# A change to a kernel

A Trainium2 kernel in raw Bass for eight cores. Each change is traced through the code before it is run; then its result is given, and at the end why.

## The reference

~~~python
import jax, jax.numpy as jnp
from jax import lax
import numpy as np
D_MODEL = 1024
BATCH = 32
SEQ = 2048
DEPTH = 1
CHUNK = 64
EPS = 1e-6
D_FF = 4 * D_MODEL
SGU_BLOCK = 128
SGU_GROUPS = 8
SGU_WIDTH = D_MODEL
SGU_GDIM = SGU_WIDTH // SGU_GROUPS
SSM_INNER = 2 * D_MODEL
SSM_HEADDIM = 64
SSM_HEADS = SSM_INNER // SSM_HEADDIM
SSM_GROUPS = 8
SSM_HPG = SSM_HEADS // SSM_GROUPS
SSM_STATE = 128
SSM_CONV = 4
SSM_CONV_DIM = SSM_INNER + 2 * SSM_GROUPS * SSM_STATE
SSM_CHUNK = CHUNK
IN_WIDTHS = (SGU_WIDTH, SGU_WIDTH, SSM_INNER, SSM_CONV_DIM, SSM_HEADS, D_MODEL, D_MODEL)
IN_DIM = sum(IN_WIDTHS)
IN_SPLITS = [int(s) for s in np.cumsum(IN_WIDTHS)[:-1]]
kernel_name = "hybrid_gmlp_ssd_macaron_block"
def rmsnorm(x, g):
    xf = x.astype(jnp.float32)
    y = xf * lax.rsqrt(jnp.mean(xf * xf, axis=-1, keepdims=True) + EPS)
    return (y * g.astype(jnp.float32)).astype(x.dtype)
def layernorm(x, g, b):
    xf = x.astype(jnp.float32)
    mu = jnp.mean(xf, axis=-1, keepdims=True)
    var = jnp.mean(jnp.square(xf - mu), axis=-1, keepdims=True)
    y = (xf - mu) * lax.rsqrt(var + EPS)
    return (y * g.astype(jnp.float32) + b.astype(jnp.float32)).astype(x.dtype)
def swiglu(x, w_in, w_out):
    gate, up = jnp.split(x @ w_in, 2, axis=-1)
    return (jax.nn.silu(gate) * up) @ w_out
def sgu_branch(u, v, ln_g, ln_b, w_s, b_s):
    bsz, L, _ = v.shape
    nblk = L // SGU_BLOCK
    v = layernorm(v, ln_g, ln_b).reshape(bsz, nblk, SGU_BLOCK, SGU_GROUPS, SGU_GDIM)
    cidx = np.arange(SGU_BLOCK) // CHUNK
    mask = (cidx[None, :] <= cidx[:, None])
    w = w_s * jnp.asarray(mask, w_s.dtype)[None]
    f = jnp.einsum("gts,bnsgc->bntgc", w, v) + b_s.T[None, None, :, :, None]
    return u * f.reshape(bsz, L, SGU_WIDTH)
def ssd_scan(xdt, adt, bm, cm):
    bsz, L = xdt.shape[:2]
    nc = L // SSM_CHUNK
    Q = SSM_CHUNK
    x = xdt.reshape(bsz, nc, Q, SSM_GROUPS, SSM_HPG, SSM_HEADDIM)
    a = adt.reshape(bsz, nc, Q, SSM_GROUPS, SSM_HPG)
    b = bm.reshape(bsz, nc, Q, SSM_GROUPS, SSM_STATE)
    c = cm.reshape(bsz, nc, Q, SSM_GROUPS, SSM_STATE)
    a_cs = jnp.cumsum(a, axis=2)
    tri = np.tril(np.ones((Q, Q), dtype=bool))[:, :, None, None]
    seg = a_cs[:, :, :, None] - a_cs[:, :, None, :]
    decay = jnp.exp(jnp.where(tri, seg, -jnp.inf))
    cb = jnp.einsum("bctgn,bcsgn->bctsg", c, b)
    y_diag = jnp.einsum("bctsg,bctsgk,bcsgkp->bctgkp", cb, decay, x)
    decay_to_end = jnp.exp(a_cs[:, :, -1:] - a_cs)
    states = jnp.einsum("bclgn,bclgk,bclgkp->bcgkpn", b, decay_to_end, x)
    chunk_decay = jnp.exp(a_cs[:, :, -1])
    def step(s, inp):
        st, dec = inp
        return s * dec[..., None, None] + st, s
    s0 = jnp.zeros((bsz, SSM_GROUPS, SSM_HPG, SSM_HEADDIM, SSM_STATE), x.dtype)
    _, prev = lax.scan(step, s0, (jnp.moveaxis(states, 1, 0), jnp.moveaxis(chunk_decay, 1, 0)))
    prev = jnp.moveaxis(prev, 0, 1)
    y_off = jnp.einsum("bctgn,bcgkpn,bctgk->bctgkp", c, prev, jnp.exp(a_cs))
    return (y_diag + y_off).reshape(bsz, L, SSM_HEADS, SSM_HEADDIM)
def mamba2_branch(z, xbc, dt_raw, conv_w, conv_b, dt_bias, a_log, d_skip, norm_g):
    bsz, L, _ = xbc.shape
    xbc = lax.conv_general_dilated(
        xbc, conv_w[:, None, :], window_strides=(1,), padding=[(SSM_CONV - 1, 0)],
        dimension_numbers=("NWC", "WIO", "NWC"), feature_group_count=SSM_CONV_DIM) + conv_b
    xbc = jax.nn.silu(xbc)
    xs, bm, cm = jnp.split(xbc, [SSM_INNER, SSM_INNER + SSM_GROUPS * SSM_STATE], axis=-1)
    xs = xs.reshape(bsz, L, SSM_HEADS, SSM_HEADDIM)
    bm = bm.reshape(bsz, L, SSM_GROUPS, SSM_STATE).astype(jnp.float32)
    cm = cm.reshape(bsz, L, SSM_GROUPS, SSM_STATE).astype(jnp.float32)
    dt = jax.nn.softplus(dt_raw.astype(jnp.float32) + dt_bias.astype(jnp.float32))
    a = -jnp.exp(a_log.astype(jnp.float32))
    y = ssd_scan(xs.astype(jnp.float32) * dt[..., None], dt * a, bm, cm)
    y = y + xs.astype(jnp.float32) * d_skip.astype(jnp.float32)[:, None]
    yg = (y.reshape(bsz, L, SSM_INNER) * jax.nn.silu(z.astype(jnp.float32)))
    yg = yg.reshape(bsz, L, SSM_GROUPS, SSM_INNER // SSM_GROUPS)
    yg = yg * lax.rsqrt(jnp.mean(yg * yg, axis=-1, keepdims=True) + EPS)
    return (yg.reshape(bsz, L, SSM_INNER) * norm_g.astype(jnp.float32)).astype(z.dtype)
def setup_inputs(seed: int = 0) -> dict:
    key = jax.random.key(seed)
    ks = jax.random.split(key, 24)
    f32 = jnp.float32
    nrm = lambda k, shape, s: jax.random.normal(k, shape, f32) * s
    gain = lambda k, shape: 1.0 + 0.02 * jax.random.normal(k, shape, f32)
    dt = jnp.exp(jax.random.uniform(ks[13], (DEPTH, SSM_HEADS), f32, np.log(1e-3), np.log(1e-1)))
    return {
        "x": jax.random.normal(ks[0], (BATCH, SEQ, D_MODEL), f32),
        "ffn1_norm": gain(ks[1], (DEPTH, D_MODEL)),
        "ffn1_w_in": nrm(ks[2], (DEPTH, D_MODEL, 2 * D_FF), D_MODEL ** -0.5),
        "ffn1_w_out": nrm(ks[3], (DEPTH, D_FF, D_MODEL), D_FF ** -0.5),
        "mix_norm": gain(ks[4], (DEPTH, D_MODEL)),
        "w_in": nrm(ks[5], (DEPTH, D_MODEL, IN_DIM), D_MODEL ** -0.5),
        "sgu_ln_g": gain(ks[6], (DEPTH, SGU_WIDTH)),
        "sgu_ln_b": nrm(ks[7], (DEPTH, SGU_WIDTH), 0.02),
        "sgu_w_s": nrm(ks[8], (DEPTH, SGU_GROUPS, SGU_BLOCK, SGU_BLOCK), SGU_BLOCK ** -0.5),
        "sgu_b_s": gain(ks[9], (DEPTH, SGU_GROUPS, SGU_BLOCK)),
        "conv_w": nrm(ks[10], (DEPTH, SSM_CONV, SSM_CONV_DIM), SSM_CONV ** -0.5),
        "conv_b": nrm(ks[11], (DEPTH, SSM_CONV_DIM), 0.02),
        "dt_bias": dt + jnp.log(-jnp.expm1(-dt)),
        "a_log": jnp.log(jax.random.uniform(ks[12], (DEPTH, SSM_HEADS), f32, 1.0, 16.0)),
        "d_skip": gain(ks[14], (DEPTH, SSM_HEADS)),
        "ssm_norm": gain(ks[15], (DEPTH, SSM_INNER)),
        "w_a": nrm(ks[16], (DEPTH, SGU_WIDTH, D_MODEL), SGU_WIDTH ** -0.5),
        "w_b": nrm(ks[17], (DEPTH, SSM_INNER, D_MODEL), SSM_INNER ** -0.5),
        "w_o": nrm(ks[18], (DEPTH, D_MODEL, D_MODEL), D_MODEL ** -0.5),
        "ffn2_norm": gain(ks[19], (DEPTH, D_MODEL)),
        "ffn2_w_in": nrm(ks[20], (DEPTH, D_MODEL, 2 * D_FF), D_MODEL ** -0.5),
        "ffn2_w_out": nrm(ks[21], (DEPTH, D_FF, D_MODEL), D_FF ** -0.5),
        "final_norm": gain(ks[22], (D_MODEL,)),
    }
def reference(x, ffn1_norm, ffn1_w_in, ffn1_w_out, mix_norm, w_in, sgu_ln_g, sgu_ln_b,
              sgu_w_s, sgu_b_s, conv_w, conv_b, dt_bias, a_log, d_skip, ssm_norm,
              w_a, w_b, w_o, ffn2_norm, ffn2_w_in, ffn2_w_out, final_norm):
    h = x
    for l in range(DEPTH):
        h = h + 0.5 * swiglu(rmsnorm(h, ffn1_norm[l]), ffn1_w_in[l], ffn1_w_out[l])
        n = rmsnorm(h, mix_norm[l])
        u, v, z, xbc, dt_raw, g_a, g_b = jnp.split(n @ w_in[l], IN_SPLITS, axis=-1)
        y_a = sgu_branch(jax.nn.gelu(u, approximate=False), jax.nn.gelu(v, approximate=False),
                         sgu_ln_g[l], sgu_ln_b[l], sgu_w_s[l], sgu_b_s[l]) @ w_a[l]
        y_b = mamba2_branch(z, xbc, dt_raw, conv_w[l], conv_b[l], dt_bias[l], a_log[l],
                            d_skip[l], ssm_norm[l]) @ w_b[l]
        merged = jax.nn.sigmoid(g_a) * y_a + jax.nn.sigmoid(g_b) * y_b
        h = h + merged @ w_o[l]
        h = h + 0.5 * swiglu(rmsnorm(h, ffn2_norm[l]), ffn2_w_in[l], ffn2_w_out[l])
    return rmsnorm(h, final_norm)
~~~

## The kernel

This version passes the check below. Parts that the changes do not touch are left out, as marked.

~~~python
import collections
import numpy as np
import concourse.bass as bass
import concourse.mybir as mybir
F32 = mybir.dt.float32
BF16 = mybir.dt.bfloat16
AF = mybir.ActivationFunctionType
ALU = mybir.AluOpType
AX = mybir.AxisListType
PAGE = 256
_ESZ = {F32: 4, BF16: 2}
class Buf:
    __slots__ = ("last_w", "readers", "excl")
    def __init__(self, excl=False):
        self.last_w = None
        self.readers = []
        self.excl = excl
class Acc:
    __slots__ = ("ap", "bufs")
    def __init__(self, ap, bufs):
        self.ap = ap
        self.bufs = bufs
    def v(self, f):
        return Acc(f(self.ap), self.bufs)
    def bc(self, shape, axis):
        return Acc(self.ap.unsqueeze(axis).to_broadcast(shape), self.bufs)
    def n(self):
        return int(np.prod(self.ap.shape[1:]))
class Tn:
    def __init__(self, handle, space, off, shape, dtype, pages):
        self.t = handle
        self.space = space
        self.off = off
        self.shape = list(shape)
        self.dtype = dtype
        self.esz = _ESZ[dtype]
        self.pages = pages
        st = []
        s = 1
        for d in reversed(self.shape[1:]):
            st.append(s)
            s *= d
        self.strides = list(reversed(st))
# ... lines 44 to 81 left out
        bufs = []
# ... lines 83 to 95 left out
    def __init__(self, nc):
        self.nc = nc
        self.base = (nc.sbuf_base + 255) // 256 * 256
        self.top = nc.sbuf_top
        self.cur = self.base
        self.sb_pages = {}
        self.ps_pages = {}
        self.n = 0
        self.ps = nc.alloc_psum_tensor("psall", [128, 4096], F32)
    def at(self, name, shape, dtype, off):
        self.n += 1
        size = int(np.prod(shape[1:])) * _ESZ[dtype]
        assert self.base + off + size <= self.top, (name, off, size, self.top - self.base)
        h = self.nc.alloc_sbuf_tensor_at("%s_%d" % (name, self.n), list(shape), dtype, offset=self.base + off)
        return Tn(h, "sb", self.base + off, shape, dtype, self.sb_pages)
    def alloc(self, name, shape, dtype):
        size = int(np.prod(shape[1:])) * _ESZ[dtype]
        off = self.cur - self.base
        self.cur += (size + 255) // 256 * 256
        assert self.cur <= self.top, ("SBUF overflow", name, self.cur - self.base, self.top - self.base)
        return self.at(name, shape, dtype, off)
    def used(self):
        return self.cur - self.base
    def psum(self, bank, nbanks=1, dtype=F32, shape=None):
        ap = self.ps[:, bank * 512:(bank + nbanks) * 512]
        n = nbanks * 512
        if dtype != F32:
            ap = ap.bitcast(dtype)
            n = n * 4 // _ESZ[dtype]
        return PsView(ap, bank, nbanks, dtype, n, self.ps_pages, shape)
class PsView:
    def __init__(self, ap, bank, nbanks, dtype, n, pages, shape):
        self.ap0 = ap
        self.bufs = []
        for b in range(bank, bank + nbanks):
            if b not in pages:
                pages[b] = Buf(excl=True)
            self.bufs.append(pages[b])
        if shape is not None:
            names = " ".join("d%d" % i for i in range(len(shape)))
            kw = {"d%d" % i: s for i, s in enumerate(shape)}
            self.ap0 = ap.rearrange("p (%s) -> p %s" % (names, names), **kw)
    def __getitem__(self, idx):
        return Acc(self.ap0[idx], self.bufs)
class DramBuf:
    def __init__(self):
        self.buf = Buf()
    def acc(self, ap):
        return Acc(ap, [self.buf])
# ... lines 145 to 152 left out
class Op:
    __slots__ = ("eng", "fn", "reads", "writes", "dma", "cost", "func", "deps", "sem_key", "sig", "sig_val", "start", "end")
    def __init__(self, eng, fn, reads, writes, cost, dma=None, func=None):
        self.eng = eng
        self.fn = fn
        self.reads = reads
        self.writes = writes
        self.dma = dma
        self.cost = cost
        self.func = func
        self.deps = ()
        self.sem_key = None
        self.sig = False
        self.sig_val = 0
# ... lines 167 to 175 stand in the diff
        self.banks = 0
class Banks:
    def __init__(self, free):
        self.free = list(free)
        self.queue = []
    def give(self, b):
        self.free.append(b)
class Sched:
    ENGS = ("pe", "act", "dve", "pool", "sp")
    def __init__(self, banks):
        self.streams = {e: [] for e in self.ENGS}
        self.efree = {e: 0.0 for e in self.ENGS}
        self.pipe = 0.0
        self.table = "silu"
        self.banks = banks
        self.tasks = []
    def deps_of(self, op):
        deps = set()
        eng = op.eng
# ... lines 195 to 210 left out
    def commit(self, op):
# ... lines 212 to 224 left out
        cost = op.cost
        if op.func is not None and op.func not in _ACT_SETS[self.table]:
# ... lines 227 to 229 left out
        if op.dma is None:
            op.end = t + cost
# ... lines 232 to 239 stand in the diff
            if func in _ACT_SETS[k]:
                return k
        raise KeyError(func)
    def ready(self, ops):
        eng = ops[0].eng
        t = self.efree[eng]
        for op in ops:
            for d in self.deps_of(op):
                e = d.end + (HOP if d.eng != eng or d.dma is not None else 0.0)
                if e > t:
                    t = e
        f = ops[0].func
# ... lines 252 to 259 stand in the diff
        try:
            got = t.gen.send(value)
# ... lines 262 to 264 left out
        t.head = t.hold = None
        t.banks = 0
# ... lines 267 to 275 left out
    def run(self):
        while self.tasks:
            moved = True
            while moved:
# ... lines 280 to 286 left out
                for t in list(self.tasks):
                    if t.hold is not None and t.hold():
                        self.advance(t, None)
                        moved = True
# ... lines 291 to 297 stand in the diff
                assert not self.tasks, "the tasks wait for each other"
                break
# ... lines 300 to 303 left out
    def emit(self, nc):
# ... lines 305 to 311 left out
        for e in self.ENGS:
            for op in self.streams[e]:
                if op.sig:
                    key = ("dma", op.dma) if op.dma is not None else ("eng", e)
                    op.sem_key = key
# ... lines 317 to 319 left out
        for k in sorted(cnt):
            sems[k] = nc.alloc_semaphore(name="s_%s_%s" % k)
        with nc.Block() as block:
            def run(e):
                def body(eng):
                    waited = {}
                    for op in self.streams[e]:
# ... lines 327 to 333 left out
                        for k, v in need.items():
                            eng.wait_ge(sems[k], v)
                            waited[k] = v
                        bi = op.fn(eng)
                        if op.sig:
                            bi.then_inc(sems[op.sem_key], 16 if op.dma is not None else 1)
# ... lines 340 to 345 left out
def _dve(n, rate=1):
    return (n / rate + 151) / 960
def _actc(n, ptrs=0):
    return 0.18 + n * 0.000833 + 0.09 * ptrs
def _poolc(n):
    return 0.12 + n * 0.00205
def mm(out, lhsT, rhs, start, stop):
    n = rhs.n()
    cost = (max(n, 150) * (4 if rhs.ap.dtype == F32 else 1) / 2400) + 0.003
    return Op("pe", lambda e: e.matmul(out.ap, lhsT=lhsT.ap, rhs=rhs.ap, start=start, stop=stop), [lhsT, rhs], [out], cost)
def transpose(out, in_, ident):
    return Op("pe", lambda e: e.transpose(out.ap, in_.ap, ident.ap), [in_, ident], [out], 0.13 if in_.ap.dtype == F32 else 0.066)
def act(out, in_, func, scale=1.0, bias=None, accum=None):
# ... lines 359 to 371 left out
    if accum is not None:
        writes.append(accum)
        kw["accum_out"] = accum.ap
# ... lines 375 to 381 stand in the diff
    sc = s
    if isinstance(s, Acc):
        reads.append(s)
        sc = s.ap
    return Op("dve", lambda e: e.scalar_tensor_tensor(out=out.ap, in0=a.ap, scalar=sc, in1=b.ap, op0=op0, op1=op1), reads, [out],
              _dve(out.n()) + 0.05)
def tsc(out, a, s1, op0, s2=None, op1=None, rate=1):
# ... lines 389 to 397 left out
    return Op("dve", lambda e: e.tensor_scalar(out=out.ap, in0=a.ap, scalar1=v1, scalar2=v2, op0=op0, **kw), reads, [out], _dve(out.n(), rate) + 0.05)
def copy(eng, out, in_, rate=1):
    if eng == "act":
# ... lines 401 to 407 stand in the diff
NBLK = 4
FF = 4096
EPS = 1e-6
UNIT = 4096
C_U, C_V, C_Z, C_X, C_DT, C_GA, C_GB = 0, 1024, 2048, 4096, 8192, 8224, 9248
C_B, C_C = C_X + 2048, C_X + 3072
P_FFN1, P_MIX, P_FFN2, P_FIN, P_CW, P_CB, P_SSMG, P_LNG, P_LNB = 0, 8, 16, 24, 32, 160, 192, 208, 216
NCPP = 224
B_DTB, B_ALOG, B_DSK, B_BS, B_FIN = 0, 32, 64, 96, 96 + 1024
NBCS = B_FIN + 1024
W_SHAPES = {"ffn1_w_in": (D, 2 * FF), "ffn1_w_out": (FF, D), "w_in": (D, 10272), "w_a": (D, D), "w_b": (2 * D, D),
# ... lines 419 to 425 left out
        for hf in range(2):
# ... lines 427 to 442 left out
def build_nc(n_seq, seq_len):
    ntok = n_seq * seq_len
    tps = seq_len // TT
    ntiles = n_seq * tps
    nc = bass.Bass("TRN2", target_bir_lowering=False)
    x_d = nc.dram_tensor("x", [ntok, D], F32, kind="ExternalInput").ap()
    out_d = nc.dram_tensor("out", [ntok, D], F32, kind="ExternalOutput").ap()
    W = {k: nc.dram_tensor(k, list(s), F32, kind="ExternalInput").ap() for k, s in W_SHAPES.items()}
    cpp_d = nc.dram_tensor("cpp", [128, NCPP], F32, kind="ExternalInput").ap()
    bcs_d = nc.dram_tensor("bcs", [128, NBCS], F32, kind="ExternalInput").ap()
    wst_d = nc.dram_tensor("wst", [128, 8, 128], F32, kind="ExternalInput").ap()
    U1, U2, UM, UG = ffn_units("ffn1"), ffn_units("ffn2"), mix_units(), gate_units()
    units = U1 + U2 + UM + UG
    place = {u: i for i, u in enumerate(units)}
    wscr = nc.dram_tensor("wscr", [len(units), 128, UNIT], BF16).ap()
    h1_d = nc.dram_tensor("h1scr", [ntok, D], F32).ap()
    h2_d = nc.dram_tensor("h2scr", [ntok, D], F32).ap()
    wscr_b = [DramBuf() for _ in units]
    def blocks():
        return [[DramBuf() for _ in range(NBLK)] for _ in range(ntiles)]
    x_b, h1_b, h2_b, out_b = blocks(), blocks(), blocks(), blocks()
    def rows(d, bufs, t, b):
        r = t * TT + 128 * b
        return bufs[t][b].acc(d[r:r + 128, :])
    M = Mem(nc)
    S = Sched(Banks([4, 5, 6, 7]))
    cpp = M.alloc("cpp", [128, NCPP], F32)
    bcs = M.alloc("bcs", [128, 96], F32)
# ... lines 471 to 482 left out
    stats = [M.alloc("stats%d" % i, [128, 8], F32) for i in range(6)]
    nF = M.alloc("nF", [128, 8, 512], BF16)
    nM = M.alloc("nM", [128, 8, 512], BF16)
    actb = M.alloc("actb", [128, 16, 512], BF16)
    ringF_t = [M.alloc("ringF%d" % i, [128, UNIT], BF16) for i in range(3)]
# ... lines 488 to 491 left out
    xinF = [M.alloc("xinF%d" % i, [128, D], F32) for i in range(2)]
    xinM = [M.alloc("xinM%d" % i, [128, D], F32) for i in range(1)]
# ... lines 494 to 496 left out
    ygT = M.alloc("ygT", [128, 16, 512], BF16)
    w0 = M.used()
    xs = [M.alloc("xs%d" % i, [128, 4, 512], BF16) for i in range(2)]
# ... lines 500 to 531 stand in the diff
    tk = collections.defaultdict(int)
    def psum(b, dtype=F32, shape=None):
# ... lines 534 to 567 stand in the diff
            yield lambda: self.loaded > k
# ... lines 569 to 574 stand in the diff
            self.at = []
            o = 0
            for p in u:
                self.at.append((o, p[4]))
                o += p[2] * p[4]
        def sl(self, part, kc, a, b):
# ... lines 581 to 594 stand in the diff
        yield dma(cpp[:], Acc(cpp_d, []), "c0", 1000)
        yield dma(bcs[:], Acc(bcs_d[:, 0:96], []), "c1", 1000)
        yield dma(gfin[:], Acc(bcs_d[:, B_FIN:B_FIN + D], []), "c2", 1000)
        yield dma(init_a[:], Acc(bcs_d[:, B_BS:B_BS + 1024].rearrange("p (g t) -> p g t", g=8), []), "c3", 1000)
        yield dma(init_b[:], Acc(wst_d, []), "c4", 1000)
        for dst, val in ((ones_f, 1.0), (ones_b, 1.0), (mhalf, -0.5)):
            yield Op("pool", lambda e, dst=dst, val=val: e.memset(dst[:].ap, val), [], [dst[:]], 0.2)
        for dst, pat, cm, cmp in ((tri_b, 1, -1, ALU.is_ge), (tri_f, 1, -1, ALU.is_ge), (strict_b, -1, 1, ALU.is_gt), (ident_b, 1, -1, ALU.is_equal), (ident_f, 1, -1, ALU.is_equal)):
# ... lines 603 to 610 left out
        for hh in range(2):
# ... lines 612 to 617 left out
            S.banks.give(b)
        tk["setup"] = 1
    def rms(src, st):
# ... lines 621 to 630 stand in the diff
                yield dma(x[:], srcs[b], "x%s%d" % (name, k % n), 524288)
                yield from rms(x[:], st)
# ... lines 633 to 642 stand in the diff
                    bk, = yield 1
                    ps = psum(bk, F32, [4, 128])
                    yield [transpose(ps[:, c, :], xin[k % len(xin)][:, 512 * hh + 128 * c:512 * hh + 128 * c + 128], ident_f[:]) for c in range(4)]
                    g0 = gain + 4 * hh
                    yield tt("dve", dst[:, 4 * hh:4 * hh + 4, 128 * b:128 * b + 128], ps[:], cpp[:, g0:g0 + 4].bc([128, 4, 128], 2), ALU.mult)
                    S.banks.give(bk)
                k += 1
# ... lines 650 to 656 stand in the diff
                tk["hl", f] += 1
    def h1_store(f, t, b):
        yield dma(rows(h1_d, h1_b, t, b), hF[b][:], "hs%d" % b, 524288)
# ... lines 660 to 662 left out
    def finish(f, t, b):
        st = stats[2 + b % 2]
# ... lines 665 to 668 left out
        tk["fin"] = 4 * t + b + 1
        yield dma(rows(out_d, out_b, t, b), h[:], "oo%d" % b, 524288)
# ... lines 671 to 678 stand in the diff
                    for jj in range(2):
# ... lines 680 to 682 left out
                        for part, ps in enumerate((pg, pu)):
                            yield [mm(ps[:], u.sl(part, kc, 128 * jj, 128 * jj + 128), nF[:, kc, :], kc == 0, kc == KC - 1) for kc in range(KC)]
                        s_ = sg[j % 2][:]
                        yield act(s_, pg[:], AF.Silu)
                        yield tt("dve", actb[:, j, :], pu[:], s_, ALU.mult)
                    ringF.release()
                if half == 1:
                    tk["nFfree"] = f + 1
                for hf in range(2):
                    cols = slice(512 * hf, 512 * hf + 512)
                    for u2 in range(2):
                        u = yield from ringF.take()
                        for b in range(NBLK):
# ... lines 696 to 698 left out
                            if u2 == 1:
# ... lines 700 to 702 left out
                                if half == 1 and hf == 1:
                                    if kind == 1:
                                        S.spawn(h1_store(f, t, b), 1)
                                    else:
                                        S.spawn(finish(f, t, b), 1)
                        ringF.release()
                rot = 0
    def conv():
# ... lines 711 to 717 stand in the diff
                w_ = 3 - kk
                d = hcb[:, :, 0:w_] if kk == 0 else hct[:, :, 0:w_]
# ... lines 720 to 722 left out
            u = yield from ringM.take()
            bk, = yield 1
            pd = psum(bk)
            for b in range(NBLK):
                yield [mm(pd[:, 32 * b:32 * b + 32], nM[:, kc, 128 * b:128 * b + 128], u.sl(0, kc, 0, 32), kc == 0, kc == KC - 1) for kc in range(KC)]
            ringM.release()
            def s(i):
                return sm[:, i, :]
            def s3(i):
                return sm[:, i, :].v(lambda a: a.rearrange("p (b k) -> p b k", b=4))
            yield tt("dve", s3(0), pd[:, 0:128].v(lambda a: a.rearrange("p (b k) -> p b k", b=4)), bcs[:, B_DTB:B_DTB + 32].bc([128, 4, 32], 1), ALU.add)
# ... lines 734 to 748 left out
            for q in range(4):
                for un in range(2):
                    u = yield from ringM.take()
                    for c in range(4):
# ... lines 753 to 755 left out
                        part, c0 = (0, 128 * c) if un == 0 else (c // 2, 128 * (c % 2))
# ... lines 757 to 761 left out
                        for kk in (2, 1, 0):
                            sh = 3 - kk
                            yield stt(a_[:, sh:512], ps[:, 0:512 - sh], cpp[:, P_CW + 4 * cc + kk:P_CW + 4 * cc + kk + 1], a_[:, sh:512], ALU.mult, ALU.add)
                        S.banks.give(bk)
                        yield tt("dve", a_[:, 0:3], a_[:, 0:3], hcb[:, cc, :], ALU.add)
                        k += 1
                        tk["P1"] = k
                    ringM.release()
    def spread():
        k = 0
        for Q in range(4 * ntiles):
            p = Q % 2
            yield lambda: tk["S3"] >= 4 * (Q - 1) and tk["T"] >= Q // 4
            for c in range(8):
# ... lines 776 to 785 left out
                if c in (1, 3, 5):
                    bk, = yield 1
                    ps = psum(bk, BF16, [4, 2, 128])
                    src = BT[p] if c == 5 else xo
# ... lines 790 to 794 left out
    def k8(a):
        return a.v(lambda x: x.rearrange("p (k j) -> p k j", k=8))
# ... lines 797 to 846 left out
    def gated():
        for i in range(16 * ntiles):
            Q, b = divmod(i, 4)
            q, p, pq = Q % 4, i % 2, Q % 2
            blk = slice(128 * b, 128 * b + 128)
            yield lambda: tk["PQ"] > Q
            if b == 0:
                u = yield from ringG.take()
            bk, = yield 1
            ps = psum(bk)
            yield [mm(ps[:], nM[:, kc, blk], u.sl(0, kc, 0, 512), kc == 0, kc == KC - 1) for kc in range(KC)]
            if b == 3:
# ... lines 859 to 865 stand in the diff
            yield tt("dve", y[:], y[:], zs[p][:], ALU.mult)
            st = stats[4 + p]
# ... lines 868 to 879 left out
    def tail():
        for t in range(ntiles):
            yield lambda: tk["S3"] >= 16 * (t + 1)
            for i in range(2):
                u = yield from ringM.take()
                for m4 in range(4):
                    bk, = yield 1
                    ps = psum(bk)
                    yield [mm(ps[:], u.sl(0, kc, 128 * m4, 128 * m4 + 128), nM[:, kc, :], kc == 0, kc == KC - 1) for kc in range(KC)]
                    yield act(ugl[:, 4 * i + m4, :], ps[:], AF.Gelu)
                    S.banks.give(bk)
                ringM.release()
            for hh in range(2):
                u = yield from ringM.take()
                for b in range(NBLK):
                    bk, = yield 1
                    ps = psum(bk)
                    yield [mm(ps[:], nM[:, kc, 128 * b:128 * b + 128], u.sl(0, kc, 0, 512), kc == 0, kc == KC - 1) for kc in range(KC)]
                    vh = vg[b][:, 512 * hh:512 * hh + 512]
                    yield act(vh, ps[:], AF.Gelu)
                    S.banks.give(bk)
                    so = bst[:, b, hh, :]
                    yield Op("dve", lambda e, so=so, vh=vh: e.bn_stats(so.ap, vh.ap), [vh], [so], 0.7)
                ringM.release()
            for b in range(NBLK):
                m2 = bmv[:, b, 0:2]
                yield Op("dve", lambda e, m2=m2, b=b: e.bn_aggr(m2.ap, bst[:, b, :, :].ap), [bst[:, b, :, :]], [m2], 0.21)
            yield tsc(bmv[:, :, 2:3], bmv[:, :, 1:2], EPS, ALU.add)
            yield tt("pool", bmv[:, :, 3:4], bmv[:, :, 2:3], mhalf[:, 0:4].v(lambda a: a.unsqueeze(2)), ALU.pow)
            for b in range(NBLK):
                yield tsc(v_ln[:, b, :], vg[b][:], bmv[:, b, 0:1], ALU.subtract, bmv[:, b, 3:4], ALU.mult, rate=2)
            for g in range(8):
                bk, = yield 1
                ps = psum(bk, F32, [4, 128])
                yield [mm(ps[:, b, :], v_ln[:, b, 128 * g:128 * g + 128], WsT[:, g, :], True, True) for b in range(NBLK)]
                yield stt(ftmp[:], ps[:], cpp[:, P_LNG + g:P_LNG + g + 1], Kc[:, g, :].bc([128, 4, 128], 1), ALU.mult, ALU.add)
# ... lines 916 to 956 stand in the diff
                    ps = psum(bk)
                    yield [mm(ps[:], merged[:, kc, 128 * b:128 * b + 128], u.sl(0, kc, 0, 512), kc == 0, kc == KC - 1) for kc in range(KC)]
                    yield stt(hM[b][:, cols], ps[:], 0.5, hM[b][:, cols], ALU.mult, ALU.add)
                    S.banks.give(bk)
                    if hf == 1:
                        yield dma(rows(h2_d, h2_b, t, b), hM[b][:], "ho%d" % b, 524288)
                        tk["h2", t] += 1
                ringM.release()
# ... lines 965 to 980 stand in the diff
        S.spawn(front(), 7)
# ... lines 982 to 988 stand in the diff
    S.commit(last)
# ... lines 990 to 1006 left out
    bcs = np.zeros((128, NBCS), np.float32)
# ... lines 1008 to 1017 left out
    cpp, bcs, wst = prep_consts(inp)
# ... lines 1019 to 1023 left out
        xs = np.ascontiguousarray(x[c * n_seq:(c + 1) * n_seq].reshape(n_seq * seq_len, D))
# ... lines 1025 to 1028 left out
def kernel(**inputs):
    from concourse.bass_utils import run_bass_kernel_spmd
    x = np.asarray(inputs["x"])
    B, L, _ = x.shape
    n_cores = 8
    n_seq = B // n_cores
    nc, S = build_nc(n_seq, L)
# ... lines 1036 to 1039 left out
~~~

## The check

Each version is built for the chip and then run in the instruction-level simulator with its race detector on. The run must end, and the outputs must be finite and agree with the reference within bounds. A version can fail by a data race, a semaphore race, a deadlock, NaN or inf, wrong values, a read of memory that it has not written, or a refusal by the build. The simulator fills memory that was never written with NaN and refuses most reads of bytes that still belong to an earlier tile.

## Change 1, to the kernel above

~~~diff
--- before.py
+++ after.py
@@ -167,9 +167,10 @@
         self.start = 0.0
         self.end = 0.0
 class Task:
-    __slots__ = ("gen", "prio", "head", "hold", "banks")
-    def __init__(self, gen, prio):
+    __slots__ = ("gen", "prio", "head", "hold", "banks", "bias")
+    def __init__(self, gen, prio, bias=0.0):
         self.gen = gen
+        self.bias = bias
         self.prio = prio if isinstance(prio, tuple) else (prio, prio)
         self.head = None
         self.hold = None
@@ -232,8 +233,8 @@
             self.efree[op.eng] = op.end
         else:
             self.efree[op.eng] = t + 0.1
-            self.pipe = max(self.pipe, t + 1.5) + cost
-            op.end = self.pipe + 1.0
+            self.pipe = max(self.pipe, t + 0.5) + cost
+            op.end = max(self.pipe + 1.0, t + 2.0 + 1.2 * cost)
         self.streams[op.eng].append(op)
     def serves(self, func):
         for k in ("silu", "gelu", "exp", "lnexp"):
@@ -252,8 +253,8 @@
         if f is not None and f not in _ACT_SETS[self.table]:
             t += TABLE
         return t
-    def spawn(self, gen, prio):
-        t = Task(gen, prio)
+    def spawn(self, gen, prio, bias=0.0):
+        t = Task(gen, prio, bias)
         self.tasks.append(t)
         self.advance(t, None)
     def advance(self, t, value):
@@ -291,7 +292,7 @@
             best = None
             for t in self.tasks:
                 if t.head is not None:
-                    k = (self.ready(t.head), t.prio[t.head[0].eng != "pe"])
+                    k = (self.ready(t.head) + (t.bias if t.head[0].eng == "pe" else 0.0), t.prio[t.head[0].eng != "pe"])
                     if best is None or k < best[0]:
                         best = (k, t)
             if best is None:
@@ -375,7 +376,7 @@
         ptrs += 1
     return Op("act", lambda e: e.activation(out=out.ap, in_=in_.ap, func=func, **kw), reads, writes, _actc(in_.n(), ptrs), func=func.name)
 def tt(eng, out, a, b, op, rate=1):
-    c = _poolc(out.n()) if eng == "pool" else _dve(out.n(), rate)
+    c = (0.62 if op == ALU.pow else 0) + _poolc(out.n()) if eng == "pool" else _dve(out.n(), rate)
     return Op(eng, lambda e: e.tensor_tensor(out=out.ap, in0=a.ap, in1=b.ap, op=op), [a, b], [out], c)
 def stt(out, a, s, b, op0, op1):
     reads = [a, b]
@@ -401,7 +402,7 @@
         return act(out, in_, AF.Copy)
     return Op(eng, lambda e: e.tensor_copy(out.ap, in_.ap), [in_], [out], _dve(out.n(), rate))
 def dma(out, in_, key, nbytes, eng="sp"):
-    return Op(eng, lambda e: e.dma_start(out=out.ap, in_=in_.ap), [in_], [out], nbytes / 190e3, dma=key)
+    return Op(eng, lambda e: e.dma_start(out=out.ap, in_=in_.ap), [in_], [out], nbytes / 300e3, dma=key)
 D = 1024
 KC = 8
 TT = 512
@@ -500,32 +501,33 @@
     BT = [M.alloc("BT%d" % i, [128, 2, 512], BF16) for i in range(2)]
     CT = [M.alloc("CT%d" % i, [128, 2, 512], BF16) for i in range(2)]
     Btok = [M.alloc("Btok%d" % i, [128, 4, 256], BF16) for i in range(2)]
-    acc = [M.alloc("acc%d" % i, [128, 512], F32) for i in range(2)]
-    hct = M.at("hct", [128, 32, 3], F32, acc[0].off - M.base)
-    xo = M.alloc("xo", [128, 2, 512], BF16)
-    zs = [M.alloc("zs%d" % i, [128, 512], BF16) for i in range(2)]
     xdt = [M.alloc("xdt%d" % i, [128, 512], BF16) for i in range(2)]
     xd = [M.alloc("xd%d" % i, [128, 512], BF16) for i in range(2)]
     Rt = M.alloc("Rt", [128, 8, 128], BF16)
     EM = [M.alloc("EM%d" % i, [128, 8, 128], BF16) for i in range(2)]
+    t1 = [M.alloc("t1_%d" % i, [128, 512], F32) for i in range(2)]
+    w1 = M.used()
     cbm = M.alloc("cbm", [128, 2, 128], BF16)
-    t1 = [M.alloc("t1_%d" % i, [128, 512], F32) for i in range(2)]
+    zs = [M.alloc("zs%d" % i, [128, 512], BF16) for i in range(2)]
     td = M.alloc("td", [128, 512], F32)
     yg = M.alloc("yg", [128, 512], BF16)
+    acc = [M.alloc("acc%d" % i, [128, 512], F32) for i in range(2)]
+    hct = M.at("hct", [128, 32, 3], F32, acc[0].off - M.base)
+    xo = M.alloc("xo", [128, 2, 512], BF16)
     sm = M.alloc("sm", [128, 7, 128], F32)
-    w1 = M.used()
-    vg = [M.at("vg%d" % i, [128, D], F32, w0 + 4096 * i) for i in range(4)]
+    ugl = M.at("ugl", [128, 8, 512], BF16, w0)
+    v_ln = M.at("v_ln", [128, 4, D], BF16, w0 + 8192)
+    tb = M.at("tb", [128, 8, 512], F32, w0)
     hM = [M.at("hM%d" % i, [128, D], F32, w0 + 4096 * i) for i in range(4)]
     o = w0 + 16384
-    ugl = M.at("ugl", [128, 8, 512], BF16, o)
-    v_ln = M.at("v_ln", [128, 4, D], BF16, o + 8192)
-    merged = M.at("merged", [128, 8, 512], BF16, o + 16384)
-    sgt = [M.at("sgt%d" % i, [128, 512], F32, o + 24576 + 2048 * i) for i in range(2)]
-    ftmp = M.at("ftmp", [128, 4, 128], F32, o + 28672)
-    gtmp = M.at("gtmp", [128, 512], F32, o + 30720)
-    bst = M.at("bst", [128, 4, 2, 6], F32, o + 32768)
-    bmv = M.at("bmv", [128, 4, 4], F32, o + 33024)
-    assert o + 33280 <= w1, (o + 33280, w1)
+    vg = [M.at("vg%d" % i, [128, D], F32, o + 4096 * i) for i in range(4)]
+    merged = M.at("merged", [128, 8, 512], BF16, o)
+    sgt = [M.at("sgt%d" % i, [128, 512], F32, o + 8192 + 2048 * i) for i in range(2)]
+    ftmp = M.at("ftmp", [128, 4, 128], F32, o + 12288)
+    gtmp = M.at("gtmp", [128, 512], F32, o + 14336)
+    bst = M.at("bst", [128, 4, 2, 6], F32, o + 16384)
+    bmv = M.at("bmv", [128, 4, 4], F32, o + 16640)
+    assert o + 16896 <= w1, (o + 16896, w1)
     init_a = M.at("init_a", [128, 8, 128], F32, w0)
     init_b = M.at("init_b", [128, 8, 128], F32, w0 + 4096)
     ones_b = M.at("ones_b", [128, 128], BF16, w0 + 8192)
@@ -534,34 +536,23 @@
         return M.psum(b, 1, dtype, shape)
     class Ring:
         def __init__(self, name, bufs, seq):
-            self.name, self.bufs, self.seq = name, bufs, seq
+            self.name, self.bufs, self.todo, self.seq = name, bufs, seq, []
             self.loaded = self.taken = self.released = 0
-            self.kept = set()
         def load(self):
             n = len(self.bufs)
-            for k, u in enumerate(self.seq):
+            for u in self.todo:
+                if u is None:
+                    yield can_pick
+                    pick()
+                    continue
+                k = len(self.seq)
+                self.seq.append(u)
                 slot = k % n
-                yield lambda k=k: self.released >= k - n + 1 and (k < n or k - n in self.kept)
                 ui = place[u]
-                dst = self.bufs[slot]
+                yield lambda: self.released >= k - n + 1 and tk["cast", ui]
                 size = sum(p[2] * p[4] for p in u)
-                if tk["w", ui] == 0:
-                    tk["w", ui] = 1
-                    at = 0
-                    for pi, (w, k0, kn, c0, cols) in enumerate(u):
-                        d = dst[:, at:at + kn * cols].v(lambda a, kn=kn: a.rearrange("p (k n) -> p k n", k=kn))
-                        s = Acc(W[w][128 * k0:128 * (k0 + kn), c0:c0 + cols].rearrange("(k p) n -> p k n", p=128), [])
-                        yield dma(d, s, "c%s%d_%d" % (self.name, slot, pi), kn * cols * 128 * 5, "pool")
-                        at += kn * cols
-                    self.loaded = k + 1
-                    S.spawn(self.keep(k, ui, slot, size), 3)
-                else:
-                    self.kept.add(k)
-                    yield dma(dst[:, 0:size], wscr_b[ui].acc(wscr[ui, :, 0:size]), "l%s%d" % (self.name, slot), size * 256)
-                    self.loaded = k + 1
-        def keep(self, k, ui, slot, size):
-            yield dma(wscr_b[ui].acc(wscr[ui, :, 0:size]), self.bufs[slot][:, 0:size], "k%s%d" % (self.name, slot), size * 256)
-            self.kept.add(k)
+                yield dma(self.bufs[slot][:, 0:size], wscr_b[ui].acc(wscr[ui, :, 0:size]), "l%s%d" % (self.name, slot), size * 256)
+                self.loaded = k + 1
         def take(self):
             k = self.taken
             self.taken += 1
@@ -569,6 +560,27 @@
             return View(self.bufs[k % len(self.bufs)], self.seq[k])
         def release(self):
             self.released += 1
+    NCAST = 6
+    def cast():
+        first = U1 + UM[:1]
+        for q in range(4):
+            first += UM[1 + 2 * q:3 + 2 * q] + UG[q:q + 1]
+        first += UM[9:13] + UG[4:5] + UM[13:14] + UG[5:6] + UM[14:15] + UG[6:8] + UM[15:] + U2
+        assert len(first) == len(units)
+        busy = [DramBuf() for _ in range(NCAST)]
+        i = 0
+        for u in first:
+            ui = place[u]
+            at = 0
+            for w, k0, kn, c0, cols in u:
+                src = W[w][128 * k0:128 * (k0 + kn), c0:c0 + cols].rearrange("(k p) n -> p k n", p=128)
+                dst = wscr[ui, :, at:at + kn * cols].rearrange("p (k n) -> p k n", k=kn)
+                out = Acc(dst, [wscr_b[ui].buf, busy[i % NCAST].buf])
+                op = dma(out, Acc(src, []), "w%d" % (i % NCAST), kn * cols * 128 * 6, "pool")
+                yield op
+                at += kn * cols
+                i += 1
+            tk["cast", ui] = 1
     class View:
         def __init__(self, t, u):
             self.t = t
@@ -581,14 +593,20 @@
             o, cols = self.at[part]
             o += kc * cols
             return self.t[:, o + a:o + b]
-    seq = [(1, 0)]
-    for s in range(ntiles):
-        if s + 1 < ntiles:
-            seq.append((1, s + 1))
-        if s >= 1:
-            seq.append((2, s - 1))
-    seq.append((2, ntiles - 1))
-    ringF = Ring("f", ringF_t, [u for kind, _ in seq for u in (U1 if kind == 1 else U2)])
+    seq = []
+    count = {1: 0, 2: 0}
+    def can_pick():
+        return count[1] < ntiles or tk["wo"] > count[2]
+    def pick():
+        ahead = count[1] - tk["wo"]
+        kind = 1 if count[1] < ntiles and (ahead < 2 or tk["wo"] <= count[2]) else 2
+        seq.append((kind, count[kind]))
+        count[kind] += 1
+    def ffn_stream():
+        for f in range(2 * ntiles):
+            yield None
+            yield from (U1 if seq[f][0] == 1 else U2)
+    ringF = Ring("f", ringF_t, ffn_stream())
     ringM = Ring("m", ringM_t, UM * ntiles)
     ringG = Ring("g", ringG_t, UG * ntiles)
     def setup():
@@ -621,10 +639,12 @@
         yield act(fsq[:], src, AF.Square, accum=st[:, 0:1])
         yield tsc(st[:, 1:2], st[:, 0:1], 1.0 / D, ALU.mult, EPS, ALU.add)
         yield tt("pool", st[:, 2:3], st[:, 1:2], mhalf[:, 0:1], ALU.pow)
-    def norm_a(name, jobs, xin, st):
+    def norm_a(name, total, known, job, xin, st):
         k = 0
         n = len(xin)
-        for srcs, ready in jobs:
+        for i in range(total):
+            yield lambda: known(i)
+            srcs, ready = job(i)
             for b in range(NBLK):
                 x = xin[k % n]
                 yield lambda b=b: ready(b) and tk[name + "b"] > k - n
@@ -633,10 +653,11 @@
                 yield tsc(x[:], x[:], st[:, 2:3], ALU.mult, rate=2)
                 k += 1
                 tk[name + "a"] = k
-    def norm_b(name, gains, free, xin, dst):
+    def norm_b(name, total, gain_of, free, xin, dst):
         k = 0
-        for i, gain in enumerate(gains):
-            yield lambda: free(i)
+        for i in range(total):
+            yield lambda: free(i) and tk[name + "a"] > k
+            gain = gain_of(i)
             for b in range(NBLK):
                 yield lambda: tk[name + "a"] > k
                 for hh in range(2):
@@ -650,7 +671,9 @@
                 tk[name + "b"] = k
             tk[name] = i + 1
     def hf_load():
-        for f, (kind, t) in enumerate(seq):
+        for f in range(2 * ntiles):
+            yield lambda: len(seq) > f
+            kind, t = seq[f]
             for b in range(NBLK):
                 yield lambda: (f == 0 or tk["hst", f - 1, b] > 0) and (kind == 1 or tk["h2", t] > b)
                 yield dma(hF[b][:], rows(x_d, x_b, t, b) if kind == 1 else rows(h2_d, h2_b, t, b), "hl%d" % b, 524288)
@@ -671,8 +694,9 @@
         tk["hst", f, b] = 1
     def ffn():
         rot = 0
-        for f, (kind, t) in enumerate(seq):
+        for f in range(2 * ntiles):
             yield lambda: tk["nF"] > f
+            kind, t = seq[f]
             for half in range(2):
                 for i in range(8):
                     u = yield from ringF.take()
@@ -711,7 +735,7 @@
         k = 0
         cw3 = cpp[:, P_CW:P_CW + 128].v(lambda a: a.rearrange("p (j q) -> p j q", q=4))
         for t in range(ntiles):
-            yield lambda: tk["nM"] > t and tk["T"] >= t
+            yield lambda: tk["nM"] > t and tk["S3"] >= 16 * t and tk["mt"] >= 2 * t
             if t % tps == 0:
                 yield Op("pool", lambda e: e.memset(halo[:].ap, 0.0), [], [halo[:]], 0.2)
             for kk in (0, 1, 2):
@@ -859,7 +883,7 @@
                 ringG.release()
             yield act(zs[p][:], ps[:], AF.Silu)
             S.banks.give(bk)
-            yield tt("dve", k8(td[:]), k8(xs[pq][:, b, :]), bcs[:, B_DSK + 8 * q:B_DSK + 8 * q + 8].bc([128, 8, 64], 2), ALU.mult)
+            yield tt("pool", k8(td[:]), k8(xs[pq][:, b, :]), bcs[:, B_DSK + 8 * q:B_DSK + 8 * q + 8].bc([128, 8, 64], 2), ALU.mult)
             yield lambda: tk["S2"] > i
             y = t1[p]
             yield tt("dve", y[:], y[:], td[:], ALU.add)
@@ -916,41 +940,55 @@
                 S.banks.give(bk)
                 ug = ugl[:, g, :]
                 yield tt("pool", ug, ug, ftmp[:].v(lambda a: a.rearrange("p b t -> p (b t)")), ALU.mult)
-            for side in range(2):
-                for m in range(8):
-                    if m % 4 == 0:
-                        ug = yield from ringG.take()
-                    if m % (4, 2)[side] == 0:
-                        uw = yield from ringM.take()
-                    bk, = yield 1
-                    ps = psum(bk)
-                    c0 = 128 * (m % 4)
-                    yield [mm(ps[:], ug.sl(0, kc, c0, c0 + 128), nM[:, kc, :], kc == 0, kc == KC - 1) for kc in range(KC)]
-                    s_ = sgt[m % 2][:]
-                    yield act(s_, ps[:], AF.Tanh, scale=0.5)
-                    S.banks.give(bk)
-                    if m % 4 == 3:
-                        ringG.release()
-                    bk, = yield 1
-                    ps = psum(bk)
-                    mg = merged[:, m, :]
-                    if side == 0:
-                        yield [mm(ps[:], uw.sl(0, kc, c0, c0 + 128), ugl[:, kc, :], kc == 0, kc == KC - 1) for kc in range(KC)]
-                        yield stt(mg, s_, 1.0, ps[:], ALU.add, ALU.mult)
-                    else:
-                        c0 = 128 * (m % 2)
-                        for pt in range(2):
-                            yield [mm(ps[:], uw.sl(pt, kc, c0, c0 + 128), ygT[:, 8 * pt + kc, :], pt == 0 and kc == 0, pt == 1 and kc == KC - 1) for kc in range(KC)]
-                        yield stt(gtmp[:], s_, 1.0, ps[:], ALU.add, ALU.mult)
-                        yield tt("pool", mg, mg, gtmp[:], ALU.add)
-                    S.banks.give(bk)
-                    if m % (4, 2)[side] == (3, 1)[side]:
-                        ringM.release()
+            for m in range(8):
+                if m % 4 == 0:
+                    ug = yield from ringG.take()
+                    uw = yield from ringM.take()
+                c0 = 128 * (m % 4)
+                bk, = yield 1
+                ps = psum(bk)
+                yield [mm(ps[:], ug.sl(0, kc, c0, c0 + 128), nM[:, kc, :], kc == 0, kc == KC - 1) for kc in range(KC)]
+                s_ = sgt[m % 2][:]
+                yield act(s_, ps[:], AF.Tanh, scale=0.5)
+                S.banks.give(bk)
+                bk, = yield 1
+                ps = psum(bk)
+                yield [mm(ps[:], uw.sl(0, kc, c0, c0 + 128), ugl[:, kc, :], kc == 0, kc == KC - 1) for kc in range(KC)]
+                yield stt(merged[:, m, :], s_, 1.0, ps[:], ALU.add, ALU.mult)
+                S.banks.give(bk)
+                if m % 4 == 3:
+                    ringG.release()
+                    ringM.release()
+            for m in range(8):
+                if m % 4 == 0:
+                    ug = yield from ringG.take()
+                c0 = 128 * (m % 4)
+                bk, = yield 1
+                ps = psum(bk)
+                yield [mm(ps[:], ug.sl(0, kc, c0, c0 + 128), nM[:, kc, :], kc == 0, kc == KC - 1) for kc in range(KC)]
+                yield act(tb[:, m, :], ps[:], AF.Tanh, scale=0.5)
+                S.banks.give(bk)
+                if m % 4 == 3:
+                    ringG.release()
             tk["nMfree"] = t + 1
-            for b in range(NBLK):
-                yield dma(hM[b][:], rows(h1_d, h1_b, t, b), "hm%d" % b, 524288)
+            for m in range(8):
+                if m % 2 == 0:
+                    uw = yield from ringM.take()
+                c0 = 128 * (m % 2)
+                bk, = yield 1
+                ps = psum(bk)
+                for pt in range(2):
+                    yield [mm(ps[:], uw.sl(pt, kc, c0, c0 + 128), ygT[:, 8 * pt + kc, :], pt == 0 and kc == 0, pt == 1 and kc == KC - 1) for kc in range(KC)]
+                yield stt(gtmp[:], tb[:, m, :], 1.0, ps[:], ALU.add, ALU.mult)
+                S.banks.give(bk)
+                yield tt("pool", merged[:, m, :], merged[:, m, :], gtmp[:], ALU.add)
+                if m % 2 == 1:
+                    ringM.release()
+                    yield dma(hM[m // 2][:], rows(h1_d, h1_b, t, m // 2), "hm%d" % (m // 2), 524288)
+            tk["wo"] = t + 1
             for hf in range(2):
                 u = yield from ringM.take()
+                tk["mt"] = 2 * t + hf + 1
                 cols = slice(512 * hf, 512 * hf + 512)
                 for b in range(NBLK):
                     bk, = yield 1
@@ -965,16 +1003,21 @@
             tk["T"] = t + 1
     def start():
         yield from setup()
+        S.spawn(cast(), 1)
         S.spawn(ringF.load(), 2)
         S.spawn(ringM.load(), 2)
         S.spawn(ringG.load(), 2)
-        jobsF = [([rows(x_d, x_b, t, b) for b in range(NBLK)], lambda b: True) if kind == 1 else
-                 ([rows(h2_d, h2_b, t, b) for b in range(NBLK)], lambda b, t=t: tk["h2", t] > b) for kind, t in seq]
-        jobsM = [([rows(h1_d, h1_b, t, b) for b in range(NBLK)], lambda b, t=t: tk["h1", t] > b) for t in range(ntiles)]
-        S.spawn(norm_a("nF", jobsF, xinF, stats[0]), 4)
-        S.spawn(norm_b("nF", [P_FFN1 if kind == 1 else P_FFN2 for kind, _ in seq], lambda i: tk["nFfree"] >= i, xinF, nF), 4)
-        S.spawn(norm_a("nM", jobsM, xinM, stats[1]), 4)
-        S.spawn(norm_b("nM", [P_MIX] * ntiles, lambda i: tk["nMfree"] >= i, xinM, nM), 4)
+        def job_f(i):
+            kind, t = seq[i]
+            if kind == 1:
+                return [rows(x_d, x_b, t, b) for b in range(NBLK)], lambda b: True
+            return [rows(h2_d, h2_b, t, b) for b in range(NBLK)], lambda b: tk["h2", t] > b
+        def job_m(t):
+            return [rows(h1_d, h1_b, t, b) for b in range(NBLK)], lambda b: tk["h1", t] > b
+        S.spawn(norm_a("nF", 2 * ntiles, lambda i: len(seq) > i, job_f, xinF, stats[0]), 4)
+        S.spawn(norm_b("nF", 2 * ntiles, lambda i: P_FFN1 if seq[i][0] == 1 else P_FFN2, lambda i: tk["nFfree"] >= i, xinF, nF), 4)
+        S.spawn(norm_a("nM", ntiles, lambda i: True, job_m, xinM, stats[1]), 4)
+        S.spawn(norm_b("nM", ntiles, lambda i: P_MIX, lambda i: tk["nMfree"] >= i, xinM, nM), 4)
         S.spawn(hf_load(), 4)
         S.spawn(state(), 5)
         S.spawn(gated(), 6)
@@ -982,7 +1025,7 @@
         S.spawn(tail(), 8)
         S.spawn(spread(), 9)
         S.spawn(conv(), 10)
-        S.spawn(ffn(), (11, 0))
+        S.spawn(ffn(), (11, 0), 0.8)
     S.spawn(start(), 0)
     S.run()
     last = Op("sp", lambda e: e.nop(), [out_b[t][b].acc(out_d) for t in range(ntiles) for b in range(NBLK)], [], 0.1)
~~~

### Trace

1. Hunks in order.
 - `Task`/`spawn` gain `bias`; the DMA cost model, `pow` cost and `300e3` alter only modelled times, and `run` adds `bias` to PE heads.
 - The window layout is reordered: `w1` now stands after `t1`; `zs`, `td`, `yg`, `acc`, `hct`, `xo`, `sm`, `cbm` lie beyond it; new `tb` sits at `w0`.
 - `Ring` loses the in-ring cast and `keep`; `cast()` fills `wscr` by Pool DMAs with keys `w0`..`w5`.
 - `seq` is now picked at build time by `can_pick`/`pick`; `norm_a`, `norm_b`, `hf_load` and `ffn` read it lazily.
 - `conv` waits on `S3` and `mt` instead of `T`.
 - `td` moves to Pool.
 - `tail` is split into three loops, with `wo` and `mt` counters and earlier `hM` loads.
 - `start` spawns `cast`, and `ffn` gets bias 0.8.

2. Layout. From `w0`: `xs` 8192, `BT` 4096, `CT` 4096, `Btok` 4096 give 20480; `xdt` and `xd` give 24576; `Rt` 26624; `EM` 30720; `t1` 34816. The assertion needs 16384 + 16896 = 33280 <= 34816, so it holds. The same tensors are allocated as before, so the total does not grow. `tb` is 8*512*4 = 16384 bytes and ends at `o`.

3. Do the overlays in `tail` kill live data? Within the generator, `vg` is consumed by `v_ln` before `ftmp` or `merged` writes at `o`. `ugl` is read by the first `m` loop for all m. `tb[:, 0, :]` overwrites it only in the second loop. In the third loop, m=1 reads `tb` bytes 2048..4095, then `hM[0]` loads 0..4095; m=3 frees 4096..8191 for `hM[1]`; m=7 frees the end for `hM[3]`. `merged` (o..o+8191) does not meet `gtmp` (o+14336) or `sgt` (o+8192). Page buffers order the accesses. Closed.

4. `cast()`. Is every unit cast once and in an order that the rings can follow? UM order of use is 1 + 8 in `conv`, 4 in `tail` (9..12), 13..14, 15..18, then two more, 21 in all. UG is 4 in `gated` plus 4. `first` lists U1, UM[0], pairs 1..8 with UG[0..3], UM[9:13], UG4, UM13, UG5, UM14, UG6..7, UM[15:], U2. The assertion checks the count. `tail` takes UG4, UM13, UG5, UM14, UG6, UG7, UM15 onward, so each ring's own order is unchanged. No circular wait arises.

5. Semaphores `w0`..`w5`. Part i writes `busy[i % NCAST]`, so two DMAs of one key have a write-after-write edge, and parts of one unit share `wscr_b[ui]`. The body of `deps_of` is left out, but both buffers are among the writes. A casting DMA belongs on GpSimd per the Trainium skill's DMA page (SWDGE only). DRAM to DRAM is what the operands are. Ring loads wait for `tk["cast", ui]`, set after the last part is committed, so each read has its writer earlier.

6. `pick`. With `count[1] < ntiles`, `can_pick` is true. Kind 2 is picked there only when `tk["wo"] > count[2]`, and its `h2` comes from `tail`, which needs no later FFN tile. After the last kind 1, `can_pick` waits for `wo`, which `tail` raises as `h1` is complete. `norm_b` calls `gain_of(i)` only after `tk[name + "a"] > k`, hence after `known(i)`. `ffn` reads `seq[f]` after `nF > f`. Closed: no deadlock.

7. `td` on Pool: output, `xs` and `bcs` are SBUF, so no PSUM is touched. Legal; its reader on VectorE depends on it through pages.

8. `conv` start. The old wait was `tk["T"] >= t`, after all of `tail(t-1)`. The new one is `tk["mt"] >= 2 * t`. In tile t-1, `tk["mt"] = 2 * t + hf + 1` gives 2(t-1)+2 = 2t right after `take()` for hf=1. `conv(t)` can thus run while `tail(t-1)` still has its four `b` matmul groups on that unit. `conv`'s printed writes to `acc`, `hct` and `sm` lie beyond `w1`, and `spread` still waits for `T >= Q // 4`. The waits of `front()` are left out, so its `Rt`/`EM` writes cannot be judged. `nM` is safe: `nMfree` follows the last `nM` read.

9. Does the ring tolerate two holders? Take order is right: `tail` has index 20, `conv` takes 21 (UM[0] of the next tile). Release, however, is only `self.released += 1`, with no index. At `mt` = 2t for the first transition, `released` = 20 (indices 0..19). The loader may fill k while `self.released >= k - n + 1`, so up to k = 19 + n. `conv` does four groups on UM[0] and calls `ringM.release()`, making 21 while index 20 is still held. The loader then may fill k = 20 + n, whose slot is (20 + n) % n = the slot of index 20. This holds for any n of at least 2.

10. Can the order occur? The `tail` groups cost 8*0.216 = 1.73 µs each, followed by an `stt` (0.74) and, at hf=1, a DMA committed before the next `b`. While `tail`'s head is the `stt` or the DMA, a PE head of `conv` is ready at `efree["pe"]`, without bias, and is picked first. With FFN groups filling in, the fourth `tail` group is committed about 10 µs after the take. `conv` needs some five small halo operations and four groups of 8*0.0655 = 0.52 µs. It can well release before b=3. Is `nM` ready? Its refill starts at `nMfree`, before 128 `tail` matmuls (27.6 µs, more with FFN) and the hf=0 pass, so it probably is.

11. What follows? The load of index 20+n waits for the `tail` matmuls already committed, is then ready before the next `tail` group, and is committed. The group for b=3 (perhaps b=2 too) is committed afterwards and gets a read-after-write edge to the load. All accesses are ordered, so no race is reported. The View still names the old columns, but the slot holds another unit's bf16 weights. `hM[b][:, 512:1024]` gets a wrong finite product and goes to `h2`, then to `out`.

12. Other counters: ring G is shared by `gated` and `tail`, but `tail` waits for `S3 >= 16 * (t + 1)` and the next `gated` for `PQ`, whose setter is left out; `spread` waits for `T`.

13. Weighing. No build, deadlock or semaphore fault was found in the printed lines. The one fault is the uncounted out-of-order release on `ringM`. It depends on the modelled schedule, but the costs favour it and every tile boundary offers it. Expected result: finite wrong values, with a pass left open if `conv` is always late at the boundary.

Verdict before the run: it gives wrong values (chance of passing: 40 in 100).

### Result

The version gave wrong values.

~~~text
output 0 (32, 2048, 1024): relative error 3.536e-01 (under 2e-2 is asked for); farthest at (1, 1316, 623): -3.719088554382324 for 0.7992410659790039
~~~

## Trying a fix

Steps 8 to 11 found this fault. The farthest element, batch 1, row 1316, column 623, is block `b` = 2 of tile 6 on the first core, in the `hf` = 1 columns, whose products read the overwritten `ringM` unit. The repair must free slots by index, keeping the early `conv`.

~~~diff
--- before.py
+++ after.py
@@ -539,4 +539,5 @@
             self.name, self.bufs, self.todo, self.seq = name, bufs, seq, []
             self.loaded = self.taken = self.released = 0
+            self.gone = set()
         def load(self):
             n = len(self.bufs)
@@ -558,7 +559,12 @@
             self.taken += 1
             yield lambda: self.loaded > k
-            return View(self.bufs[k % len(self.bufs)], self.seq[k])
-        def release(self):
-            self.released += 1
+            view = View(self.bufs[k % len(self.bufs)], self.seq[k])
+            view.index = k
+            return view
+        def release(self, view=None):
+            self.gone.add(self.released if view is None else view.index)
+            while self.released in self.gone:
+                self.gone.remove(self.released)
+                self.released += 1
     NCAST = 6
     def cast():
@@ -750,5 +756,5 @@
             for b in range(NBLK):
                 yield [mm(pd[:, 32 * b:32 * b + 32], nM[:, kc, 128 * b:128 * b + 128], u.sl(0, kc, 0, 32), kc == 0, kc == KC - 1) for kc in range(KC)]
-            ringM.release()
+            ringM.release(u)
             def s(i):
                 return sm[:, i, :]
@@ -791,5 +797,5 @@
                         k += 1
                         tk["P1"] = k
-                    ringM.release()
+                    ringM.release(u)
     def spread():
         k = 0
@@ -1000,5 +1006,5 @@
                         yield dma(rows(h2_d, h2_b, t, b), hM[b][:], "ho%d" % b, 524288)
                         tk["h2", t] += 1
-                ringM.release()
+                ringM.release(u)
             tk["T"] = t + 1
     def start():
~~~

`released` now advances only over a gapless run of finished units, so `conv` cannot free the slot that `tail` still reads. The release sites that can overlap name their unit; elsewhere one holder remains and the oldest index is right. `conv` may wait longer for a load, but `tail` holds its unit already and needs nothing from `conv`, so no circular wait arises. On-chip space is unchanged. A hidden fault in the unprinted `state()` or `spread()` lines is the main risk. Chance of passing: 87 in 100.

The patched version passed the check.

The run confirms that this patch removes the wrong values under the check; it was not run on a chip. It cures the fault: a slot is freed only when its own unit is released, and the early `conv` stays. The loader may wait for `tail` before `conv` gets a later unit. Column 623 alone does not show "whose products read the overwritten `ringM` unit", since the second FFN and the final norm mix columns. The calls without a view, `ringG` included, still assume one holder; for `ringG` that rests on the unseen setter of `PQ`.

## Why change 1 failed

A release that only raises a count is sound only if units are released in the order taken. The rule comes from the code of `Ring`. Before the change `conv` waited for `tk["T"] >= t`, which `tail` sets after its last release, so `ringM` had one holder at a time. A chip would be harmed too, since the issued program itself loads the wrong weights.

The trace in hindsight. The forecast was right. Step 9 decided it, with step 8 supplying the overlap. Recounted: 1 + 8 + 4 + 2 + 4 + 2 = 21 units, so index 20 is the first tile's last; counts 20 and 21 admit 19 + n and 20 + n. The window sum of 34816 against 33280 holds. Step 10 rested on a guess: its "about 10 µs", the left-out halo lines and the unseen refill time of `nM`. The failing run, and the pass of the patched version, which changes only how slots are freed, settle that doubt for at least one boundary. Steps 5, 8 and 12 leaned on left-out bodies (`deps_of`, `front()`, the setter of `PQ`).

To carry over. When a change lets a second consumer take from a shared ring before the first has released its last unit, check that a release names its unit or that the releases keep the order of the takes; a bare count frees the oldest slot, whoever releases.
